# A change to a kernel

A Trainium2 kernel in Tile. Each change is traced through the code before it is run; then its result is given, and at the end why.

## The inputs

From the reference program:

~~~python
D_MODEL = 2048
BATCH = 1
SEQ = 256
DEPTH = 2
GRID_W = 64
CTX_LEN = 256
N_MIXERS = 4
NORM_EPS = 1e-6
POOL_WINDOWS = (2, 4, 8, 16)
POOL_GROUP = D_MODEL // len(POOL_WINDOWS)
NA_HEAD_DIM = 64
NA_HEADS = D_MODEL // NA_HEAD_DIM
NA_KH = 8
NA_KW = 16
ROPE_BASE = 10000.0
SG_CHUNK = 128
SG_WIDTH = D_MODEL
SG_GROUPS = 16
RW_HEAD_DIM = 64
RW_HEADS = D_MODEL // RW_HEAD_DIM
RW_DECAY_LORA = max(32, int(round(1.8 * D_MODEL ** 0.5 / 32)) * 32)
RW_ICLR_LORA = max(32, int(round(1.8 * D_MODEL ** 0.5 / 32)) * 32)
RW_GATE_LORA = max(32, int(round(0.6 * D_MODEL ** 0.8 / 32)) * 32)
RW_GN_EPS = 64e-5
D_FF = 5504
kernel_name = "hybrid_pool_natten_gmlp_rwkv7_dit"
~~~

The reference program's inputs, by name, type and shape:

~~~text
x: float32 [1, 256, 2048]
c: float32 [1, 2048]
ctx: float32 [1, 256, 2048]
c_ctx: float32 [2048]
norm1_g: float32 [2, 2048]
norm2_g: float32 [2, 2048]
w_mod: float32 [2, 2048, 12288]
b_mod: float32 [2, 12288]
ffn_w_gate: float32 [2, 2048, 5504]
ffn_w_up: float32 [2, 2048, 5504]
ffn_conv_w: float32 [2, 3, 5504]
ffn_conv_b: float32 [2, 5504]
ffn_w_down: float32 [2, 5504, 2048]
final_norm_g: float32 [2048]
pool_w: float32 [1, 4, 512, 512]
pool_b: float32 [1, 2048]
pool_scale: float32 [1, 2048]
na_w_qkv: float32 [1, 2048, 6144]
na_rpb: float32 [1, 32, 15, 31]
na_w_o: float32 [1, 2048, 2048]
sg_w_in: float32 [0, 2048, 4096]
sg_b_in: float32 [0, 4096]
sg_norm_g: float32 [0, 2048]
sg_w_s: float32 [0, 16, 128, 128]
sg_b_s: float32 [0, 16, 128]
sg_w_o: float32 [0, 2048, 2048]
rw_mu: float32 [0, 2, 6, 2048]
rw_w_rkv: float32 [0, 3, 2048, 2048]
rw_w0: float32 [0, 2, 2048]
rw_w1: float32 [0, 2, 2048, 96]
rw_w2: float32 [0, 2, 96, 2048]
rw_a0: float32 [0, 2, 2048]
rw_a1: float32 [0, 2, 2048, 96]
rw_a2: float32 [0, 2, 96, 2048]
rw_g1: float32 [0, 2048, 256]
rw_g2: float32 [0, 256, 2048]
rw_k_k: float32 [0, 2048]
rw_k_a: float32 [0, 2048]
rw_r_k: float32 [0, 32, 64]
rw_ln_g: float32 [0, 2048]
rw_ln_b: float32 [0, 2048]
rw_w_o: float32 [0, 2048, 2048]
~~~

## The kernel

This version passes the check below. Parts that the changes do not touch are left out, as marked.

~~~python
from contextlib import ExitStack
import numpy as np
import concourse.bass as bass
import concourse.tile as tile
from concourse import mybir
from concourse.masks import make_identity
from concourse._compat import with_exitstack
F32 = mybir.dt.float32
F32R = mybir.dt.float32r
AF = mybir.ActivationFunctionType
ALU = mybir.AluOpType
AX = mybir.AxisListType
PSUM = bass.MemoryType.PSUM
P = 128
D = 2048
KT = D // P
T = 256
F = 5504
NF = F // P
H = 32
W = 64
EPS = 1e-6
MASKED = -1.0e30
BAND = 160
NK = BAND + T
PAD = 8
POOL_WINDOWS = (2, 4, 8, 16)
NS = 8
NC = 6
LEAD = 18
RATE = 20
PMAX = 30
PACE = 3.5
NRH = 3
GATES = (16, 22)
_VEC = [
# ... lines 37 to 42 left out
_OFF = {}
# ... lines 44 to 47 left out
NVEC = _n
@with_exitstack
def kernel_body(ctx: ExitStack, tc: tile.TileContext, xT, cxT, wmod, wg, wu, wd, wp,
                         wq, wv, wo, vec, cc, rope, inv, strips, out):
    nc = tc.nc
    main = ctx.enter_context(tc.tile_pool(name="main", bufs=1))
    wst = ctx.enter_context(tc.tile_pool(name="wst", bufs=3))
    whp = ctx.enter_context(tc.tile_pool(name="whp", bufs=3))
    ap0 = ctx.enter_context(tc.tile_pool(name="ap0", bufs=1))
    pp = ctx.enter_context(tc.tile_pool(name="pp", bufs=1, space=PSUM))
    nbank = [None]
    def bank(tag, name):
        if tag == "d" and nbank[0] is not None:
            nbank[0] += 1
            if nbank[0] % 4 == 0:
                tag = "m"
        return pp.tile([P, 512], F32, tag=tag, bufs={"gu": 4, "d": 3, "m": 1}[tag], name=name)
    def flat(a):
        return a.rearrange("p s t -> p (s t)")
    vt = main.tile([P, NVEC], F32, name="vt")
    nc.sync.dma_start(vt, vec)
    def V(name):
        a, b = _OFF[name]
        return vt[:, a:b]
    ones = main.tile([P, P], F32, name="ones")
    nc.gpsimd.memset(ones, 1.0)
    minus_half = main.tile([P, 4], F32, name="minus_half")
    nc.gpsimd.memset(minus_half, -0.5)
    ident = main.tile([P, P], F32, name="ident")
    make_identity(nc, ident)
    sc2 = main.tile([P, KT, 2], F32, name="sc2")
    nc.sync.dma_start(sc2, cc)
    nc.scalar.activation(sc2, sc2, AF.Silu)
    hl = main.tile([P, KT, T], F32, name="hl")
# ... lines 82 to 84 left out
    RING = {"wst": 3, "wm": 2, "wa": 1}
    rooms = ["wst"] * 3 + ["wm"] * 2 + ["wa"]
    def lend(ks):
        rooms[:] = [r for r in rooms if r in RING or r in ks] + [k for k in ks if k not in rooms]
    def stage(name):
        r = rooms.pop(0)
        rooms.append(r)
        if r in RING:
            return wst.tile([P, 1024], F32, tag=r, bufs=RING[r], name=name)
        return ap0.tile([P, 1024], F32, tag=f"A{r}", name=name)
    LAST = [None]
    def load(src, cols, name):
        ts = []
        for j in range(0, cols, 1024):
            n = min(1024, cols - j)
            t = stage(f"{name}_{j}")
            LAST[0] = nc.sync.dma_start(t[:, :n], src(j, j + n)).ins
            ts.append((t, n))
        return ts
    def split(ts, name, share=0):
        parts = []
        for j, (t, n) in enumerate(ts):
# ... lines 107 to 109 left out
            hi = pool.tile([P, 1024], F32R, tag="wh", name=f"{name}h{j}")
            lo = pool.tile([P, 1024], F32R, tag="wl", name=f"{name}l{j}")
# ... lines 112 to 118 left out
        return parts
    def ld(src, name, share=0):
        return split(load(lambda a, b: src[:, a:b], 2048, name), name, share)
    modT = {}
    both = (0, 1)
    def by_row(ps, at):
        return ps.rearrange("p (i j c) -> p i c j", i=4, j=4)[:, :, at : at + 2, :]
    def finish_mod(l, ch, mt):
        which, q = divmod(ch, 4)
        mt2 = flat(mt)
        nc.vector.tensor_tensor(mt2, mt2, V(f"bm_{l}")[:, 8 * ch : 8 * ch + 8], op=ALU.add)
        if which in (1, 4):
            nc.vector.scalar_tensor_tensor(mt2, mt2, 1.0, V(f"g{1 if which == 1 else 2}_{l}")[:, 8 * q : 8 * q + 8],
                                           op0=ALU.add, op1=ALU.mult)
        modT[l, ch] = mt
    def mod_pe(chs, sc, pool):
        ps = bank("m", f"mod{chs[0]}")
        for c, ch in enumerate(chs):
            for g in range(4):
# ... lines 138 to 144 left out
                if ch == chs[-1] and g == 3:
                    ev = pool.tile([P, 512], F32, tag="t2", name=f"modev{ch}")
# ... lines 147 to 149 left out
        with tc.high_priority() if ch in (0, 4, 8, 16) else ExitStack():
# ... lines 151 to 153 left out
            for c, ch in enumerate(chs):
                r = main.tile([P, 4, 2], F32, name=f"modT0_{ch}")
                nc.vector.tensor_reduce(out=r, in_=by_row(p2, 2 * c), axis=AX.X, op=ALU.add)
                finish_mod(0, ch, r)
    m0 = main.tile([P, 4, 4, 2], F32, name="modT0")
    for q in range(4):
        modT[0, 20 + q] = m0[:, q]
    m1 = main.tile([P, 24, 4, 2], F32, name="modT1")
    for ch in range(24):
        modT[1, ch] = m1[:, ch]
    def mod_pieces(pool):
        sums = pool.tile([P, 32, 16], F32, name="modr")
# ... lines 166 to 168 left out
        def fold(acc, at, name):
            t = f0.tile([P, 512], F32, tag="t2", name=f"modu_{name}")
            nc.vector.transpose(t, acc)
            ins = nc.vector.tensor_reduce(out=sums[:, at], in_=t.rearrange("p (k r) -> p k r", r=32), axis=AX.X,
                                          op=ALU.add)
            folded[:] = [ins.ins]
        tags = ["wm"] * 2
        def staged(name):
            tags.append(tags.pop(0))
            if tags[-1] == "macc":
                return pool.tile([P, 1024], F32, tag="macc", bufs=1, name=name)
            return wst.tile([P, 1024], F32, tag="wm", bufs=RING["wm"], name=name)
        def sums_of(name):
            return wst.tile([P, 1024], F32, tag="wa", bufs=1, name=name).rearrange("p (s n) -> p s n", s=2)
# ... lines 183 to 216 left out
        def second_gates():
# ... lines 218 to 233 left out
            for k in range(0, KT, 2):
                t = staged(f"back{k}").rearrange("p (k s t) -> p k s t", k=2, s=2)
                nc.sync.dma_start(t, home[k // 4][:, k % 4 : k % 4 + 2])
                for kk in range(2):
                    for s in both:
                        v = (hc if s else hl)[:, k + kk, :]
                        nc.vector.scalar_tensor_tensor(v, v, M(0, 5, k + kk, s), t[:, kk, s, :], op0=ALU.mult, op1=ALU.add)
                yield 1.5
            tags.append("macc")
        def spread(lo, n, c, name):
            with tc.high_priority():
                ps = bank("d", name)
                nc.tensor.matmul(ps[:, : 16 * n], flat(quad), flat(sums[:, lo : lo + n]), start=True, stop=True)
            v = ps[:, : 16 * n].rearrange("p (c s i b) -> p c s i b", s=2 if c == 0 else 1, i=4, b=4)
            for b in range(4):
                own = slice(32 * b, 32 * b + 32)
                for s in both if c == 0 else (0,):
                    q = slice(c, c + (n // 2 if c == 0 else n))
                    nc.vector.tensor_tensor(m1[own, q, :, s], v[own, :, s, :, b], dup[0][own, q, :, s], op=ALU.add)
            s = slice(0, 2 if c == 0 else 1)
            q = m1[:, 4:8, :, s] if c == 0 else m1[:, 16:20, :, s]
            g = dup[1 if c == 0 else 2][:, :, :, s]
            nc.vector.scalar_tensor_tensor(q, q, 1.0, g, op0=ALU.add, op1=ALU.mult)
# ... lines 257 to 261 left out
        yield 0.5
        spread(0, 16, 0, "modt_a")
        spread(16, 16, 8, "modt_b")
        yield 0.5
    def M(l, which, k, s):
        return modT[l, which * 4 + k // 4][:, k % 4, s : s + 1]
    class Norm:
        def __init__(self, streams, pool, name, ends=1):
            self.streams, self.pool, self.name, self.ends = streams, pool, name, ends
            self.n = T * len(streams)
            self.acc = None
            self.last = []
            self.sq = {}
        def add(self, h_of, k, streams=None):
            if k not in self.sq:
                self.sq[k] = self.pool.tile([P, 512], F32, tag="t2", name=f"{self.name}q{k}")
                if k >= KT - self.ends:
                    self.last.append(self.sq[k])
            sq = self.sq[k]
            streams = streams or self.streams
            with self.urgent(k):
                for s in streams:
                    nc.scalar.activation(sq[:, T * s : T * s + T], h_of(s)[:, k, :], AF.Square)
                if self.acc is None:
                    self.acc = sq
                elif k < KT - self.ends:
                    q = slice(T * streams[0], T * streams[-1] + T)
                    nc.vector.tensor_tensor(self.acc[:, q], self.acc[:, q], sq[:, q], op=ALU.add)
        def urgent(self, k):
            return tc.high_priority() if self.ends > 1 and k >= KT - self.ends - 1 else ExitStack()
        def totals(self, js=None):
            js = js or range(self.n // P)
            nj = len(js)
            sqs = [self.acc] + self.last
            na = len(sqs)
            ps = bank("d", f"{self.name}s{js[0]}")
            for i, sq in enumerate(sqs):
                for j, at in enumerate(js):
                    nc.tensor.matmul(ps[:, na * j + i : na * j + i + 1], sq[:, P * at : P * at + P], ones[:, 0:1],
                                     start=True, stop=True)
            v = main.tile([P, 4], F32, name=f"{self.name}v{js[0]}")[:, :nj]
            nc.vector.tensor_reduce(out=v, in_=ps[:, 0 : na * nj].rearrange("p (j a) -> p j a", a=na), axis=AX.X, op=ALU.add)
            nc.vector.tensor_scalar(v, v, 1.0 / D, EPS, op0=ALU.mult, op1=ALU.add)
            return v
        def power(self, v):
            nc.gpsimd.tensor_tensor(v, v, minus_half[:, : v.shape[1]], op=ALU.pow)
        def spread(self, v, js, pb):
            dg = self.pool.tile([P, 512], F32, tag="t2", name=f"{self.name}d{js[0]}")
            for i, j in enumerate(js):
                nc.vector.tensor_scalar(dg[:, P * i : P * i + P], ident, v[:, j : j + 1], None, op0=ALU.mult)
            n = P * len(js)
            nc.tensor.matmul(pb[:, :n], ones, dg[:, :n], start=True, stop=True)
            return pb
        def rstd(self):
            v = self.totals()
            self.power(v)
            return self.spread(v, range(self.n // P), bank("d", f"{self.name}b"))
        def one(self, s):
            with tc.high_priority():
                v = self.totals(range(2 * s, 2 * s + 2))
                self.power(v)
                return self.spread(v, range(2), bank("d", f"{self.name}b{s}"))
    A = {}
    def normalise(l, which, h_of, streams, rstd, pool, ks=range(KT), keep=A):
        for k in ks:
            keep[k] = ap0.tile([P, 2, 2, T], F32R, tag=f"A{k}", name=f"A{k}_{l}_{which}")
        y = None
        for s, k in [(s, k) for s in streams for k in ks] if l else [(s, k) for k in ks for s in streams]:
            a = keep[k]
            if l or s == streams[0]:
                y = pool.tile([P, 2, T], F32, tag="t2", name=f"nrm{l}{which}{k}_{s}")
            if True:
                nc.vector.scalar_tensor_tensor(y[:, s], h_of(s)[:, k, :], M(l, which + 1, k, s),
                                               rstd[s] if type(rstd) is list else rstd[:, T * s : T * s + T],
                                               op0=ALU.mult, op1=ALU.mult)
                hi, lo, v = a[:, 0, s, :], a[:, 1, s, :], y[:, s]
                if l == 1 and s == 0:
                    hi, lo, v = by_column(hi), by_column(lo), v.rearrange("p (r c) -> p r c", c=W)
                nc.scalar.activation(hi, v, AF.Identity, bias=M(l, which, k, s))
                if l == 0 and k % 2 and k < 12:
                    nc.scalar.activation(y[:, s], y[:, s], AF.Identity, bias=M(l, which, k, s))
                    nc.gpsimd.tensor_tensor(a[:, 1, s, :], y[:, s], a[:, 0, s, :].bitcast(F32), op=ALU.subtract)
                    continue
                ins = nc.vector.scalar_tensor_tensor(lo, v, M(l, which, k, s), hi.bitcast(F32),
                                                     op0=ALU.add, op1=ALU.subtract)
            if l == 1 and (s, k) == (0, 1):
                hold[:] = [ins.ins]
    chunks = [list(range(f, min(f + 4, NF))) for f in range(0, NF, 4)]
    v_first = []
    dram = ctx.enter_context(tc.tile_pool(name="dram", bufs=1, space=bass.MemoryType.DRAM))
    band = [[dram.tile([4, P, BAND], F32, name=f"band{q}_{hb}") for hb in range(H // 4)] for q in range(2)]
    def band_pieces():
        for hb in range(H // 4):
            for q in range(2):
                for r in range(4):
                    rows = slice(W * (r % 2) + 32 * q, W * (r % 2) + 32 * q + 32)
                    a = 2 - 2 * (r // 2)
                    src = strips[4 * hb : 4 * hb + 4, rows, :].rearrange("h q (a c) -> h q a c", c=W)
                    dst = band[q][hb].rearrange("h (q r) (a c) -> h q r a c", r=4, a=4)
                    for h in range(4):
                        nc.sync.dma_start(dst[h, :, r], src[h, :, a : a + 4, 24 * q : 24 * q + 40])
                    yield
    moves = band_pieces()
    with ExitStack() as ph0:
        p0 = ph0.enter_context(tc.tile_pool(name="p0", bufs=1, reuse_waits="tile"))
        f0 = ph0.enter_context(tc.tile_pool(name="f0", bufs=6, reuse_waits="tile"))
        hc = p0.tile([P, KT, T], F32, name="hc")
        away = ph0.enter_context(tc.tile_pool(name="away", bufs=1, space=bass.MemoryType.DRAM))
        home = [away.tile([P, 4, 2, T], F32, name=f"home{g}") for g in range(4)]
        def h_of(s):
            return hc if s else hl
        def act_tile(name, dt):
            return f0.tile([P, 2, 512], dt, tag="act", bufs=7, name=name)
        PART = {}
        wsh = p0.tile([P, 2, NS, 2], F32, name="wsh")
        def late(f):
            res = []
            for q in range(2):
                if f < NC:
                    r = PART[f][:, q]
                    nc.gpsimd.tensor_tensor(r, r, late_norm[0], op=ALU.mult)
                else:
                    with ExitStack() as now:
                        if f == NC:
                            now.enter_context(tc.high_priority())
                        r = f0.tile([P, 512], F32, tag="t2", name=f"late{f}_{q}")
                        nc.vector.tensor_tensor(r, HELD[f, q], late_norm[0], op=ALU.mult)
                for s in both:
                    v = r[:, T * s : T * s + T]
                    nc.scalar.activation(v, v, AF.Identity, bias=wsh[:, q, f, s : s + 1])
                res.append(r)
            return res
        def gate0(f, pg, pu):
            g1 = f0.tile([P, 2, T], F32, tag="t2", name=f"g1_{f}")
            nc.scalar.activation(flat(g1), pg, AF.Identity, scale=V("cw1_0")[:, f : f + 1], bias=V("cb_0")[:, f : f + 1])
            pg3 = pg.rearrange("p (s t) -> p s t", s=2)
            nc.vector.scalar_tensor_tensor(g1[:, :, 1:T], pg3[:, :, 0 : T - 1], V("cw0_0")[:, f : f + 1],
# ... lines 399 to 401 left out
            sg = f0.tile([P, 512], F32, tag="t2", name=f"sg_{f}")
            nc.scalar.activation(sg, flat(g1), AF.Silu)
            nc.vector.tensor_tensor(sg, sg, pu, op=ALU.mult)
            if f == NS - 1:
                a = mp.tile([P, 2, 512], F32R, tag="macc", bufs=1, name=f"act_{f}")
# ... lines 407 to 410 left out
            nc.scalar.copy(a[0], sg)
            nc.vector.tensor_tensor(a[1], sg, a[0].bitcast(F32), op=ALU.subtract)
            return a, sg
        acts = {}
        HELD = {}
        late_norm = []
        with ExitStack() as phs:
            st = phs.enter_context(tc.tile_pool(name="st", bufs=2, reuse_waits="tile"))
            sc = st.tile([P, 32 * KT + 30], F32, bufs=1, name="sc")
            nc.gpsimd.memset(sc, 0.0)
            nc.vector.tensor_copy(sc[:, 30:].rearrange("p (k c) -> p k c", c=32)[:, :, 0:2], sc2)
            for g in range(4):
                nc.sync.dma_start(hl[:, 4 * g : 4 * g + 4, :], xT[:, 4 * g : 4 * g + 4, :])
                nc.sync.dma_start(hc[:, 4 * g : 4 * g + 4, :], cxT[:, 4 * g : 4 * g + 4, :])
            n1 = Norm(both, f0, "n1")
            for k in range(KT):
                n1.add(h_of, k)
            pr = n1.rstd()
            rs1 = st.tile([P, 512], F32, bufs=1, name="rs1")
            nc.scalar.copy(rs1, pr)
            n2 = Norm(both, p0, "n2")
            n2.acc = p0.tile([P, 512], F32, name="n2acc")
            nc.gpsimd.memset(n2.acc, 0.0)
            n2.pool = f0
            WP = T + 2 * PAD
            pads = []
            for j in range(2):
                t = st.tile([P, 2, WP], F32, bufs=1, name=f"pad{j}")
# ... lines 439 to 441 left out
            for j in range(2):
                t = st.tile([P, 158], F32, bufs=1, name=f"sh{j}")
                nc.gpsimd.memset(t, 0.0)
                shs.append(t)
            READY = set()
            shifted = []
            added = []
            def shifts(g):
                READY.add(g)
                v = shs[g % 2][:, 30:].rearrange("p (k c) -> p k c", c=32)
                shifted[:] = [nc.vector.tensor_copy(v[:, :, 0:2], modT[0, 12 + g]).ins]
            def mods():
                for g in range(4):
                    for chs in ([g, 4 + g], [8 + g], [16 + g], [12 + g]) if g else ([4], [0], [8], [16], [12]):
                        yield from mod_pe(chs, sc, f0)
                    shifts(g)
            pump0 = mods()
            done = [0]
            def need(n):
                while done[0] < n:
                    next(pump0, None)
                    done[0] += 1
            STEPS = (9, 9, 9, 9, 13, 13, 17, 17)
            def windows(pad, win, name):
                src, w = pad, 1
                while w < win:
                    n = WP - 2 * w + 1
                    if w == 1:
                        dst = st.tile([P, 2, WP], F32, tag="ws", name=name)[:, 0 : pad.shape[1]]
                    nc.vector.tensor_tensor(dst[:, :, :n], src[:, :, :n], src[:, :, w : w + n], op=ALU.add)
                    src, w = dst, 2 * w
                return src, PAD - win // 2
            def pooled(pf, pad, inv_t, win, name):
                src, o = windows(pad, win, name)
                for s in both:
                    nc.gpsimd.tensor_tensor(pf[:, s, :], src[:, s, o : o + T], inv_t, op=ALU.mult)
                nc.vector.tensor_tensor(pf, pf, pad[:, :, PAD : PAD + T], op=ALU.subtract)
            def parts_of(pf, k):
                ph = ap0.tile([P, 2, 2, T], F32R, tag=f"A{k}", name=f"ph{k}")
                nc.scalar.copy(ph[:, 0], pf)
                nc.vector.tensor_tensor(ph[:, 1], pf, ph[:, 0].bitcast(F32), op=ALU.subtract)
                return ph
            def pool_mm(ps, parts, pa, i, m):
                hi, lo = parts[i // 2]
                c = 512 * (i % 2) + P * m
                rh, rl = flat(pa[i][:, 0]), flat(pa[i][:, 1])
                nc.tensor.matmul(ps, hi[:, c : c + P], rh, start=(i == 0), stop=False)
                nc.tensor.matmul(ps, hi[:, c : c + P], rl, start=False, stop=False)
                nc.tensor.matmul(ps, lo[:, c : c + P], rh, start=False, stop=(i == 3))
            def mixer(g):
                win = POOL_WINDOWS[g]
                inv_t = st.tile([P, T], F32, bufs=1, tag="inv", name=f"inv{g}")
                nc.sync.dma_start(inv_t, inv[:, g, :])
                gsc = st.tile([P, 8], F32, bufs=1, name=f"gsc{g}")
                gbi = st.tile([P, 8], F32, bufs=1, name=f"gbi{g}")
                pa = []
                banks = []
                if g == 0:
                    z = ap0.tile([P, 1024], F32, tag="A6", name="z")[:, 0:T]
# ... lines 501 to 506 left out
                    for k in range(4):
                        if k % 2 == 0:
                            room = ap0.tile([P, 2, 2, T], F32, tag=f"A{4 + k // 2}", name=f"pf{k}")
# ... lines 510 to 529 left out
                for i in range(4 if g else 0):
                    k = 4 * g + i
                    pad = pads[k % 2]
                    y = f0.tile([P, 2, T], F32, tag="t2", name=f"py{k}")
# ... lines 534 to 537 left out
                    pf = f0.tile([P, 2, T], F32, tag="t2", name=f"pf{k}")
# ... lines 539 to 543 left out
                nc.vector.tensor_tensor(gsc, modT[0, 8 + g].rearrange("p i s -> p (i s)"), V("ps")[:, 8 * g : 8 * g + 8],
                                        op=ALU.mult)
                nc.vector.tensor_tensor(gbi, gsc, V("pb")[:, 8 * g : 8 * g + 8], op=ALU.mult)
                for m in range(4):
# ... lines 548 to 554 left out
                    y = f0.tile([P, 2, T], F32, tag="t2", name=f"pz{k}")
# ... lines 556 to 569 left out
                for i in range(4):
                    k = 4 * g + i
                    a = ap0.tile([P, 2, 2, T], F32R, tag=f"A{k}", name=f"Ad{k}")
# ... lines 573 to 584 left out
            def early_shifts(g, c, sh, ts):
# ... lines 586 to 597 left out
                if (g, c) == (3, 0):
                    sums[0] = flat(st.tile([P, 2, WP], F32, tag="ws", name="shlast"))[:, 0:512]
                nc.vector.tensor_tensor(sums[0], old, pw, op=ALU.add)
            def partial(g, sh, between):
                step = 0
                c = 0
# ... lines 604 to 671 left out
            BACK = {(2, 31): range(4, 8), (3, 9): range(8, 12), (3, 17): ()}
            for g in range(4):
# ... lines 674 to 677 left out
                F = {}
                rstd = n2.acc
                def between(half):
                    if g or half > 1:
                        with tc.issue_after(first_tile[0]) if (g, half) == (0, 2) else ExitStack():
                            need(min(20 * g + LEAD + RATE * (half + 1) // 32, 20 * g + LEAD + PMAX))
                    if (g, half) == (0, 4):
                        next(first)
                    if (g, half) in BACK:
                        lend(BACK[g, half])
                    if g == 3 and half == NRH:
                        n2.total = n2.totals()
                        n2.power(n2.total)
                    if g == 3 and half == NRH + 1:
                        nc.scalar.copy(rstd, n2.spread(n2.total, range(4), bank("d", "n2b")))
                        late_norm.append(rstd)
                    if todo and done[0] > todo[0] and half >= last[0] + 2:
                        last[0] = half
                        todo.pop(0)
                        next(mix)
                    k = (half - NRH - 1) // 2
                    if g == 3 and 0 <= k < 12 and (half - NRH) % 2:
                        with ExitStack() as behind:
                            for ins in shifted + added[-2:-1]:
                                behind.enter_context(tc.issue_after(ins))
                            normalise(0, 3, h_of, both, rstd, f0, range(k, k + 1), keep=F)
                    e = (half - 14) // 2
                    if g == 3 and half % 2 == 0 and 0 <= e < 8:
                        with tc.issue_after(LAST[0]):
                            nc.sync.dma_start(home[e // 2][:, :, e % 2], h_of(e % 2)[:, 4 * (e // 2) : 4 * (e // 2) + 4, :])
                    if g == 3 and half in GATES:
                        e = GATES.index(half)
                        acts[e], _ = gate0(e, *late(e))
                partial(g, shs[g % 2], between)
                for n in todo:
                    need(n)
# ... lines 714 to 717 left out
        whx = ph0.enter_context(tc.tile_pool(name="whx", bufs=1, reuse_waits="tile"))
        mp = ph0.enter_context(tc.tile_pool(name="mp", bufs=1, reuse_waits="tile"))
        quad = mp.tile([P, 4, 32], F32, name="quad")
# ... lines 721 to 726 left out
        def part():
            cost = next(pieces, 1e9)
            if cost == "scaled":
                scaled[0] = True
            elif cost == "kept":
                kept[0] = unscaled[0] > 0
            else:
                owed[0] -= cost
        def pump():
            rooms[:] = ["wst"] * 3
            owed[0] += PACE
            while owed[0] > 0.0 and not kept[0]:
                part()
        def gu_mm(ps, parts, ks):
            for k in ks:
                hi, lo = parts[k // 8]
                c = P * (k % 8)
                xh, xl = flat(A[k][:, 0]), flat(A[k][:, 1])
                nc.tensor.matmul(ps, hi[:, c : c + P], xh, start=(k == 0), stop=False)
                nc.tensor.matmul(ps, hi[:, c : c + P], xl, start=False, stop=False)
                nc.tensor.matmul(ps, lo[:, c : c + P], xh, start=False, stop=(k == KT - 1))
        def gu0(f):
            res = []
            both_parts = []
            for nm, wsrc in (("g", wg), ("u", wu)):
                parts = ld(wsrc[0, f], f"w{nm}0_{f}")
                if f > NS:
                    pump()
# ... lines 755 to 760 left out
            return res
        n3 = Norm(both, f0, "n3", 2)
        ready = []
        def by_stream(mg, parts, acts):
            n = len(acts)
            for s in both:
                for m in range(4):
                    k = 4 * mg + m
                    ps = bank("d" if s else "gu", f"d0_{s}_{k}")[:, :T]
                    own = slice(T * s, T * s + T)
                    for i in range(n):
                        hi, lo = parts[i // 2]
                        o = 512 * (i % 2) + P * m
                        xh, xl = (x[:, own] for x in acts[i])
                        nc.tensor.matmul(ps, hi[:, o : o + P], xh, start=(i == 0), stop=False)
                        nc.tensor.matmul(ps, hi[:, o : o + P], xl, start=False, stop=False)
                        nc.tensor.matmul(ps, lo[:, o : o + P], xh, start=False, stop=(i == n - 1))
                    with n3.urgent(k):
                        nc.vector.scalar_tensor_tensor(h_of(s)[:, k, :], ps, M(0, 5, k, s), h_of(s)[:, k, :],
                                                       op0=ALU.mult, op1=ALU.add)
                    n3.add(h_of, k, (s,))
                if s == 0:
                    ready.append(n3.one(0))
        def down0(c, fs, acts, after=None):
            n = len(fs)
            last = c == len(chunks) - 1
            while c > 2 and not scaled[0]:
                part()
            for mg in range(4):
                parts = split(load(lambda a, b: wd[0, mg, :, fs[0] + a // 512 : fs[0] + b // 512, :], 512 * n, f"wd0_{c}_{mg}"),
                              f"wd0_{c}_{mg}")
                if c > 0:
                    pump()
                if last and mg == 3:
                    by_stream(mg, parts, acts)
                for m in () if last and mg == 3 else range(4):
                    ps = bank("d", f"d0_{c}_{mg}_{m}")
                    for i in range(n):
                        hi, lo = parts[i // 2]
                        o = 512 * (i % 2) + P * m
                        xh, xl = acts[i]
                        nc.tensor.matmul(ps, hi[:, o : o + P], xh, start=(i == 0), stop=False)
                        nc.tensor.matmul(ps, hi[:, o : o + P], xl, start=False, stop=False)
                        nc.tensor.matmul(ps, lo[:, o : o + P], xh, start=False, stop=(i == n - 1))
                    k = 4 * mg + m
                    if last:
                        with n3.urgent(k):
                            for s in both:
                                nc.vector.scalar_tensor_tensor(h_of(s)[:, k, :], ps[:, T * s : T * s + T], M(0, 5, k, s),
                                                               h_of(s)[:, k, :], op0=ALU.mult, op1=ALU.add)
                        n3.add(h_of, k)
                    else:
                        y = f0.tile([P, 2, T], F32, tag="t2", name=f"dy{c}_{k}") if c else None
                        for s in both:
                            v = ps[:, T * s : T * s + T]
                            if c == 0:
                                nc.scalar.copy(h_of(s)[:, k, :], v)
                                continue
                            if scaled[0]:
                                nc.scalar.activation(y[:, s], v, AF.Copy, scale=M(0, 5, k, s))
                            else:
                                nc.scalar.copy(y[:, s], v)
                            nc.gpsimd.tensor_tensor(h_of(s)[:, k, :], h_of(s)[:, k, :], y[:, s], op=ALU.add)
                if after is not None:
                    after()
            unscaled[0] -= 1
            kept[0] = kept[0] and unscaled[0] > 0
        r6 = late(NC)
        normalise(0, 3, h_of, both, rstd, f0, range(12, KT))
        res = gu0(NS)
        acts[NC], sg = gate0(NC, *r6)
        rest = [e for e in range(NS) if e not in acts]
        def more():
            e = rest.pop(0) if rest else None
            if e is not None:
                acts[e], _ = gate0(e, *late(e))
        while rest and rest[0] < 4:
            more()
        down0(0, chunks[0], [acts[f] for f in chunks[0]], more)
        while rest:
            more()
        acts[NS], sg = gate0(NS, *res)
        for c, fs in enumerate(chunks):
            if c < 2:
                continue
            fs = [f for f in fs if f > NS]
            for f in fs:
                acts[f], sg = gate0(f, *gu0(f))
            down0(c - 1, chunks[c - 1], [acts[f] for f in chunks[c - 1]])
        prev = (len(chunks) - 1, chunks[-1], [acts[f] for f in chunks[-1]])
        down0(*prev)
        for _ in pieces:
            pass
        rooms.extend(["wm"] * 2 + ["wa"])
        extra.clear()
        ready.append(n3.one(1))
        rstd = [r[:, 0:T] for r in ready]
        _values(bank, nc, ld, A, wv, 0, lambda ks: normalise(1, 0, h_of, both, rstd, f0, ks), v_first)
        hold.clear()
    for _ in moves:
        pass
    tail = _attention(tc, ap0, bank, ld, A, M, hl, wq, wv, wo, rope, band, ident, v_first)
    with ExitStack() as ph2:
        f1 = ph2.enter_context(tc.tile_pool(name="f1", bufs=8, reuse_waits="tile"))
        whx = ph2.enter_context(tc.tile_pool(name="whx1", bufs=3, reuse_waits="tile"))
        extra.extend([whx] * 3)
        def h_lat(s):
            return hl
        n4 = Norm((0,), f1, "n4", 2)
        for k in range(KT):
            n4.add(h_lat, k)
        rstd = n4.one(0)
        B = {}
        def norm_b(ks):
            for k in ks:
                a = ap0.tile([P, 2, 2, T], F32R, tag=f"A{k}", name=f"B{k}")[:, 0]
                y = f1.tile([P, 512], F32, tag="t2", name=f"nrmB{k}")[:, 0:T]
                nc.vector.scalar_tensor_tensor(y, hl[:, k, :], M(1, 4, k, 0), rstd[:, 0:T], op0=ALU.mult, op1=ALU.mult)
                nc.scalar.activation(a[:, 0], y, AF.Identity, bias=M(1, 3, k, 0))
                if k % 2:
                    z = f1.tile([P, 512], F32, tag="t2", name=f"nrmBz{k}")[:, 0:T]
                    nc.scalar.activation(z, y, AF.Identity, bias=M(1, 3, k, 0))
                    nc.gpsimd.tensor_tensor(a[:, 1], z, a[:, 0].bitcast(F32), op=ALU.subtract)
                else:
                    ins = nc.vector.scalar_tensor_tensor(a[:, 1], y, M(1, 3, k, 0), a[:, 0].bitcast(F32),
                                                         op0=ALU.add, op1=ALU.subtract)
                B[k] = a
                if k == 9:
                    hold[:] = [ins.ins]
        def gu1(f):
            res = []
            pre = None
            if f == 0:
                pre = [load(lambda a, b: w[1, f][:, a:b], 2048, f"w{nm}1_{f}") for nm, w in (("g", wg), ("u", wu))]
                for q, ts in enumerate(pre):
                    first = split(ts[:1], f"w{q}1_{f}_0")
# ... lines 897 to 899 left out
                norm_b(range(KT))
            elif f == 2:
                hold.clear()
            for q, (nm, wsrc) in enumerate((("g", wg), ("u", wu))):
                parts = pre[q] if pre else ld(wsrc[1, f], f"w{nm}1_{f}", 2 if f % 4 > 1 else 0)
                ps = bank("gu", f"{nm}1_{f}")
                for j, (hi, lo) in enumerate(parts):
# ... lines 907 to 914 left out
        def gate1(f, banks):
            res = []
            for nm, ps in zip("gu", banks):
                e = f1.tile([P, 512], F32, tag="t2", name=f"e{nm}_{f}")[:, 0:T]
# ... lines 919 to 922 left out
            g1 = f1.tile([P, 512], F32, tag="t2", name=f"g1b_{f}")[:, 0:T]
            nc.scalar.activation(g1, pg, AF.Identity, scale=V("cw1_1")[:, f : f + 1], bias=V("cb_1")[:, f : f + 1])
            nc.vector.scalar_tensor_tensor(g1[:, 1:T], pg[:, 0 : T - 1], V("cw0_1")[:, f : f + 1],
                                           g1[:, 1:T], op0=ALU.mult, op1=ALU.add)
            nc.vector.scalar_tensor_tensor(g1[:, 0 : T - 1], pg[:, 1:T], V("cw2_1")[:, f : f + 1],
                                           g1[:, 0 : T - 1], op0=ALU.mult, op1=ALU.add)
            sg = f1.tile([P, 512], F32, tag="t2", name=f"sgb_{f}")[:, 0:T]
            nc.scalar.activation(sg, g1, AF.Silu)
            nc.vector.tensor_tensor(sg, sg, pu, op=ALU.mult)
            a = f1.tile([P, 2, T], F32R, tag="act", bufs=8, name=f"actb_{f}")
            nc.scalar.copy(a[:, 0], sg)
            nc.vector.tensor_tensor(a[:, 1], sg, a[:, 0].bitcast(F32), op=ALU.subtract)
            return a
        def final_gain(k):
            nc.scalar.activation(hl[:, k, :], hl[:, k, :], AF.Copy, scale=V("fg")[:, k : k + 1])
        n5 = Norm((0,), f1, "n5", 2)
        def down1(c, fs, acts, after=None):
            n = len(fs)
            last = c == len(chunks) - 1
            for mg in range(4):
                parts = split(load(lambda a, b: wd[1, mg, :, fs[0] + a // 512 : fs[0] + b // 512, :], 512 * n, f"wd1_{c}_{mg}"),
                              f"wd1_{c}_{mg}")
                for m in range(4):
                    ps = bank("d", f"d1_{c}_{mg}_{m}")
                    for i in range(n):
                        hi, lo = parts[i // 2]
                        o = 512 * (i % 2) + P * m
                        if last:
                            nc.tensor.matmul(ps[:, :T], hi[:, o : o + P], acts[i][:, 0], start=(i == 0), stop=False)
                            nc.tensor.matmul(ps[:, :T], hi[:, o : o + P], acts[i][:, 1], start=False, stop=False)
                            nc.tensor.matmul(ps[:, :T], lo[:, o : o + P], acts[i][:, 0], start=False, stop=(i == n - 1))
                            continue
                        nc.tensor.matmul(ps, hi[:, o : o + P], flat(acts[i]), start=(i == 0), stop=False)
                    for i in range(0 if last else n):
# ... lines 957 to 960 left out
                    if last:
                        with n5.urgent(k):
                            nc.vector.scalar_tensor_tensor(hl[:, k, :], ps[:, :T], M(1, 5, k, 0), hl[:, k, :],
                                                           op0=ALU.mult, op1=ALU.add)
# ... lines 965 to 967 left out
                    else:
                        y = f1.tile([P, 2, T], F32, tag="t2", name=f"dy1_{c}_{k}")
                        nc.scalar.activation(flat(y), ps, AF.Copy, scale=M(1, 5, k, 0))
                        for q in range(2):
                            nc.gpsimd.tensor_tensor(hl[:, k, :], hl[:, k, :], y[:, q], op=ALU.add)
                    if after is not None and 4 * mg + m == 1:
                        after()
        prev = None
        for c, fs in enumerate(chunks):
            acts = []
            def gate(f, banks):
                acts.append(gate1(f, banks))
            for f in fs:
                banks = gu1(f)
                if prev is None or f != fs[-1]:
                    gate(f, banks)
            if prev is not None:
                down1(*prev, lambda: gate(f, banks))
            prev = (c, fs, acts)
        down1(*prev)
        rstd = n5.one(0)
        for k in range(KT - 4, KT):
            final_gain(k)
        rs = f1.tile([P, 2, T], F32, tag="t2", name="rs5")
        nc.scalar.copy(rs[:, 0], rstd[:, 0:T])
        for j, (a, b) in enumerate(((0, 4), (4, 6), (6, 8), (8, 12), (12, 16))):
            v = hl[:, a:b, :]
            if j == 0:
                nc.gpsimd.tensor_tensor(v, v, rs[:, 0:1, :].broadcast_to([P, b - a, T]), op=ALU.mult)
            else:
                nc.vector.tensor_tensor(v, v, rstd[:, 0:T].unsqueeze(1).broadcast_to([P, b - a, T]), op=ALU.mult)
        for a, b in ((4, 6), (6, 8), (8, 12), (0, 4), (12, 16)):
            nc.sync.dma_start(out[:, a:b, :], hl[:, a:b, :])
def by_column(a):
    return a.rearrange("p (c r) -> p r c", r=T // W)
def _values(bank, nc, ld, A, wv, g, before, pv):
    pv.extend(bank("gu", f"v{g}_{i}") for i in range(4))
    for kg in range(4):
        parts = ld(wv[g, kg], f"wv{g}_{kg}")
        if before is not None:
            before(range(4 * kg, 4 * kg + 4))
        for i in range(4):
            for kk in range(4):
                k = 4 * kg + kk
                hi, lo = parts[kk // 2]
                c = 512 * (kk % 2)
                s, o = divmod(i, 2)
                xh = A[k][:, 0, s, P * o : P * o + P]
                xl = A[k][:, 1, s, P * o : P * o + P]
                nc.tensor.matmul(pv[i], xh, hi[:, c : c + 512], start=(k == 0), stop=False)
                nc.tensor.matmul(pv[i], xh, lo[:, c : c + 512], start=False, stop=False)
                nc.tensor.matmul(pv[i], xl, hi[:, c : c + 512], start=False, stop=(k == KT - 1))
def _attention(tc, ap0, bank, ld, A, M, hl, wq, wv, wo, rope, band, ident, v_first):
    nc = tc.nc
    def hi_of(k):
        return A[k][:, 0].rearrange("p s t -> p (s t)")
    def lo_of(k):
        return A[k][:, 1].rearrange("p s t -> p (s t)")
    with ExitStack() as es:
        op = es.enter_context(tc.tile_pool(name="op", bufs=1, reuse_waits="tile"))
        at = es.enter_context(tc.tile_pool(name="at", bufs=2, reuse_waits="tile"))
        rp = op.tile([P, 2, T], F32, name="rp")
        raw = at.tile([P, 2, T], F32, tag="sb", bufs=3, name="rope_rows")
        nc.sync.dma_start(raw, rope)
        for j in range(2):
            nc.gpsimd.tensor_copy(by_column(rp[:, j, :]), raw[:, j, :].rearrange("p (r c) -> p r c", c=W))
        sts = []
        for j in range(2):
            t = op.tile([P, NK], F32, name=f"bias{j}")
            nc.gpsimd.memset(t, 0.0)
            sts.append(t)
        pts = []
        for j in range(2):
            t = op.tile([P, 4, T], F32, name=f"pt{j}")
            nc.gpsimd.memset(t, 0.0)
            pts.append(t)
        qzs = []
        for j in range(2):
            t = op.tile([P, 2, T], F32R, name=f"qz{j}")
            nc.gpsimd.memset(t.bitcast(F32), 0.0)
            qzs.append(t)
        O = {}
        perm = list(range(16, 32)) + list(range(16))
        def rot(x, name):
            sh = at.tile([P, T], F32, tag="rot", bufs=1, name=name)
            nc.vector.stream_shuffle(sh, x, perm)
            nc.gpsimd.tensor_tensor(sh, sh, rp[:, 1, :], op=ALU.mult)
            nc.vector.tensor_tensor(x, x, rp[:, 0, :], op=ALU.mult)
            nc.vector.tensor_tensor(x, x, sh, op=ALU.add)
        def v_group(g):
            if g == 0:
                pv = v_first
            else:
                pv = []
                _values(bank, nc, ld, A, wv, g, None, pv)
            v = at.tile([P, 4, 512], F32, tag="v", name=f"vt{g}")
            for i in range(4):
                nc.scalar.copy(v[:, i, :], pv[i])
            return v
        KEYS = {}
        def kq_tile(m):
            kparts = ld(wq[KT + m], f"wk{m}")
            qparts = ld(wq[m], f"wq{m}")
            ps = bank("gu", f"k{m}")
            for k in range(KT):
# ... lines 1073 to 1079 left out
            kt = at.tile([P, 512], F32, tag="kt", bufs=1, name=f"kt{m}")
            nc.scalar.copy(kt, ps)
            rot(kt[:, :T], f"rk{m}")
            ks = at.tile([P, 2, 512], F32R, tag="ks", name=f"ks{m}")
            for b in range(2):
                own, other = slice(64 * b, 64 * b + 64), slice(64 - 64 * b, 128 - 64 * b)
                nc.scalar.copy(ks[own, b, :], kt[own])
                nc.vector.tensor_tensor(ks[other, b, :], kt[own], ks[own, b, :].bitcast(F32), op=ALU.subtract)
            ps = bank("gu", f"q{m}")
            for j, (hi, lo) in enumerate(qparts):
# ... lines 1090 to 1098 left out
            qt = at.tile([P, T], F32, tag="qt", bufs=1, name=f"qt{m}")
# ... lines 1100 to 1102 left out
            qd = at.tile([P, 2, T], F32R, tag="qd", name=f"qd{m}")
# ... lines 1104 to 1111 left out
        def scores(m, b, r):
# ... lines 1113 to 1115 left out
            rows = at.tile([P, 4, 40], F32, tag="rows", name=f"rows{h}_{r}")
# ... lines 1117 to 1123 left out
            sb = at.tile([P, 512], F32, tag="sb", bufs=3, name=f"sb{h}_{r}")[:, :NK]
            nm = at.tile([P, 1], F32, tag="nm", name=f"nm{h}_{r}")
            nc.vector.tensor_tensor_reduce(
                out=sb, in0=ps[:, :NK], in1=bias, scale=-1.0, scalar=3.0e38, op0=ALU.add, op1=ALU.min, accum_out=nm)
            sm = at.tile([P, 1], F32, tag="sm", name=f"sm{h}_{r}")
# ... lines 1129 to 1132 left out
        def turned(m, b, r, sb, pt):
            pT = bank("d", f"pT{2 * m + b}_{r}")
            for j, c in enumerate((BAND, BAND + P, 32) if r else (0, BAND, BAND + P)):
                nc.tensor.transpose(pT[:, P * j : P * j + P], sb[:, c : c + P], ident)
            nc.vector.tensor_copy(pt[:, r : r + 3, P * r : P * r + P], pT[:, : 3 * P].rearrange("p (j q) -> p j q", j=3))
            if r:
                nc.vector.transpose(pt[96:128, 0, 128:160], sb[0:32, 0:32])
            else:
                nc.vector.transpose(pt[0:32, 3, 96:128], sb[96:128, 128:160])
        def attend(m, v, vc):
            def finish():
                po = bank("d", f"o{m}")
                for j, i, q in ((1, 2, slice(0, T)), (2, 3, slice(0, T)), (0, 0, slice(0, BAND)), (3, 1, slice(T - BAND, T))):
                    for b in range(2):
                        c = vc + 64 * b
                        nc.tensor.matmul(po[64 * b : 64 * b + 64, q], v[:, i, c : c + 64], pts[b][:, j, q],
                                         start=(j == 1), stop=(j == 3), tile_position=(0, 64 * b))
                O[m] = op.tile([P, T], F32, name=f"O{m}")
                nc.scalar.copy(O[m].rearrange("p (r c) -> p r c", c=W), by_column(po[:, :T]))
# ... lines 1152 to 1167 left out
        def step():
            while queue:
                try:
                    next(queue[0])
                    return
                except StopIteration:
                    queue.pop(0)
# ... lines 1175 to 1184 left out
        X = {}
        def x_tile(k):
            a = ap0.tile([P, 2, 2, T], F32R, tag=f"A{k}", name=f"oA{k}")[:, 0]
            nc.scalar.copy(a[:, 0], O[k])
            nc.vector.tensor_tensor(a[:, 1], O[k], a[:, 0].bitcast(F32), op=ALU.subtract)
            X[k] = a
        def o_mm(ps, parts, ks, last=False):
            for k in ks:
                hi, lo = parts[k // 8]
# ... lines 1194 to 1204 left out
        def o_end(ps, m):
            for q in range(1 if m == KT - 1 else 2):
                ins = nc.vector.scalar_tensor_tensor(hl[:, m, :], ps[:, T * q : T * q + T], M(1, 2, m, 0), hl[:, m, :],
                                                     op0=ALU.mult, op1=ALU.add)
            return ins.ins
# ... lines 1210 to 1239 left out
def _cm(v):
    v = np.asarray(v)
    v = v.reshape(v.shape[:-1] + (v.shape[-1] // P, P))
    return np.moveaxis(v, -1, 0)
# ... lines 1244 to 1259 left out
def _strips(rpb):
    col = np.arange(W)
    start = np.clip(col - 8, 0, W - 16)
    ok = (col[None, :] >= start[:, None]) & (col[None, :] < start[:, None] + 16)
    dc = np.clip(col[None, :] - col[:, None], -15, 15) + 15
    dr = np.arange(6)[None, :] + 5 - np.arange(2)[:, None]
    s = rpb[:, dr[:, None, :, None], dc[None, :, None, :]]
    s = np.where(ok[None, None, :, None, :], s, np.float32(MASKED))
    return np.ascontiguousarray(s.reshape(H, P, 6 * W))
def kernel(**inputs):
    import concourse.bacc as _bacc
    from concourse.bass_utils import run_bass_kernel_spmd as _run
    I = {k: np.asarray(v) for k, v in inputs.items()}
# ... lines 1273 to 1275 left out
    def put(name, a):
        s, e = _OFF[name]
        vec[:, s:e] = a.reshape(P, e - s)
    def twice(v):
        return np.repeat(_cm(v).reshape(P, -1, 1), 2, axis=2)
# ... lines 1281 to 1290 left out
    def cols(w):
        n = w.shape[-1] // P
        return asc(w.reshape(KT, P, n, P).transpose(2, 1, 0, 3)).reshape(n, P, KT * P)
    def groups(w):
        n = w.shape[-1] // 512
        return asc(w.reshape(4, 4, P, n, 512).transpose(3, 0, 2, 1, 4)).reshape(n, 4, P, 2048)
# ... lines 1297 to 1306 left out
        "wv": groups(qkv[:, 2 * D :]),
# ... lines 1308 to 1311 left out
    aps = {k: nc.dram_tensor(k, a.shape, mybir.dt.from_np(a.dtype), kind="ExternalInput").ap() for k, a in arrays.items()}
    out = nc.dram_tensor("out", (P, KT, T), F32, kind="ExternalOutput").ap()
# ... lines 1314 to 1319 left out
~~~

## The check

Each version is built for the chip and then run in the instruction-level simulator with its race detector on. The run must end, and the outputs must be finite and agree with the reference within bounds. A version can fail by a data race, a semaphore race, a deadlock, NaN or inf, wrong values, a read of memory that it has not written, or a refusal by the build. The simulator fills memory that was never written with NaN and refuses most reads of bytes that still belong to an earlier tile. Tile gives a tile its slot at its first write; tiles of one tag take their slots in the order in which the code first writes them, while other ready work may be reordered; a deadlock over slots is found when the kernel is built. The race detector takes semaphore waits and drains, with what follows from them, as order. Queue order serves between TensorE's matmuls and transposes, except in the row-tile case below; on another engine it does not order a compute instruction's write after an earlier compute instruction's read, whatever the distance. It also counts as data races, when nothing orders them, two engines on one PSUM bank and 32-partition quadrant, reads included; two matmuls from different row tiles of one tiling mode into one bank and quadrant; and two Pool instructions in which different Q7 cores both read or both write the same 16 partitions, the cores being counted from each operand's start partition. A wait on an engine's compute instruction covers its earlier compute instructions. Most reads of SBUF or PSUM bytes last written under another tensor's name are refused, padding included.

## Change 1, to the kernel above

~~~diff
--- before.py
+++ after.py
@@ -330,20 +330,19 @@
             a = keep[k]
             if l or s == streams[0]:
                 y = pool.tile([P, 2, T], F32, tag="t2", name=f"nrm{l}{which}{k}_{s}")
-            if True:
-                nc.vector.scalar_tensor_tensor(y[:, s], h_of(s)[:, k, :], M(l, which + 1, k, s),
-                                               rstd[s] if type(rstd) is list else rstd[:, T * s : T * s + T],
-                                               op0=ALU.mult, op1=ALU.mult)
-                hi, lo, v = a[:, 0, s, :], a[:, 1, s, :], y[:, s]
-                if l == 1 and s == 0:
-                    hi, lo, v = by_column(hi), by_column(lo), v.rearrange("p (r c) -> p r c", c=W)
-                nc.scalar.activation(hi, v, AF.Identity, bias=M(l, which, k, s))
-                if l == 0 and k % 2 and k < 12:
-                    nc.scalar.activation(y[:, s], y[:, s], AF.Identity, bias=M(l, which, k, s))
-                    nc.gpsimd.tensor_tensor(a[:, 1, s, :], y[:, s], a[:, 0, s, :].bitcast(F32), op=ALU.subtract)
-                    continue
-                ins = nc.vector.scalar_tensor_tensor(lo, v, M(l, which, k, s), hi.bitcast(F32),
-                                                     op0=ALU.add, op1=ALU.subtract)
+            nc.vector.scalar_tensor_tensor(y[:, s], h_of(s)[:, k, :], M(l, which + 1, k, s),
+                                           rstd[s][:, 0:T] if type(rstd) is list else rstd[:, T * s : T * s + T],
+                                           op0=ALU.mult, op1=ALU.mult)
+            hi, lo, v = a[:, 0, s, :], a[:, 1, s, :], y[:, s]
+            if l == 1 and s == 0:
+                hi, lo, v = by_column(hi), by_column(lo), v.rearrange("p (r c) -> p r c", c=W)
+            nc.scalar.activation(hi, v, AF.Identity, bias=M(l, which, k, s))
+            if l == 0 and k % 2 and k < 12:
+                nc.scalar.activation(y[:, s], y[:, s], AF.Identity, bias=M(l, which, k, s))
+                nc.gpsimd.tensor_tensor(a[:, 1, s, :], y[:, s], a[:, 0, s, :].bitcast(F32), op=ALU.subtract)
+                continue
+            ins = nc.vector.scalar_tensor_tensor(lo, v, M(l, which, k, s), hi.bitcast(F32),
+                                                 op0=ALU.add, op1=ALU.subtract)
             if l == 1 and (s, k) == (0, 1):
                 hold[:] = [ins.ins]
     chunks = [list(range(f, min(f + 4, NF))) for f in range(0, NF, 4)]
@@ -774,13 +773,18 @@
                         xh, xl = (x[:, own] for x in acts[i])
                         nc.tensor.matmul(ps, hi[:, o : o + P], xh, start=(i == 0), stop=False)
                         nc.tensor.matmul(ps, hi[:, o : o + P], xl, start=False, stop=False)
-                        nc.tensor.matmul(ps, lo[:, o : o + P], xh, start=False, stop=(i == n - 1))
+                        ins = nc.tensor.matmul(ps, lo[:, o : o + P], xh, start=False, stop=(i == n - 1))
                     with n3.urgent(k):
                         nc.vector.scalar_tensor_tensor(h_of(s)[:, k, :], ps, M(0, 5, k, s), h_of(s)[:, k, :],
                                                        op0=ALU.mult, op1=ALU.add)
                     n3.add(h_of, k, (s,))
+                    if s and m == 2:
+                        with tc.high_priority(), tc.issue_after(ins.ins):
+                            ready.append(n3.spread(v, range(2), bank("d", "n3b0")))
                 if s == 0:
-                    ready.append(n3.one(0))
+                    with tc.high_priority():
+                        v = n3.totals(range(2))
+                        n3.power(v)
         def down0(c, fs, acts, after=None):
             n = len(fs)
             last = c == len(chunks) - 1
@@ -853,9 +857,22 @@
             pass
         rooms.extend(["wm"] * 2 + ["wa"])
         extra.clear()
-        ready.append(n3.one(1))
-        rstd = [r[:, 0:T] for r in ready]
-        _values(bank, nc, ld, A, wv, 0, lambda ks: normalise(1, 0, h_of, both, rstd, f0, ks), v_first)
+        def before(ks):
+            for s in both if ks[0] else (0,):
+                normalise(1, 0, h_of, (s,), ready, f0, ks)
+        def between(i, kk, ins):
+            with tc.high_priority(), tc.issue_after(ins):
+                if (i, kk) == (0, 0):
+                    v = n3.totals(range(2, 4))
+                    n3.power(v)
+                    ready.append(v)
+                elif (i, kk) == (1, 0):
+                    ready.append(n3.spread(ready.pop(), range(2), bank("d", "n3b1")))
+                else:
+                    return
+            if i:
+                normalise(1, 0, h_of, (1,), ready, f0, range(4))
+        _values(bank, nc, ld, A, wv, 0, before, v_first, between)
         hold.clear()
     for _ in moves:
         pass
@@ -1000,7 +1017,7 @@
             nc.sync.dma_start(out[:, a:b, :], hl[:, a:b, :])
 def by_column(a):
     return a.rearrange("p (c r) -> p r c", r=T // W)
-def _values(bank, nc, ld, A, wv, g, before, pv):
+def _values(bank, nc, ld, A, wv, g, before, pv, between=None):
     pv.extend(bank("gu", f"v{g}_{i}") for i in range(4))
     for kg in range(4):
         parts = ld(wv[g, kg], f"wv{g}_{kg}")
@@ -1016,7 +1033,9 @@
                 xl = A[k][:, 1, s, P * o : P * o + P]
                 nc.tensor.matmul(pv[i], xh, hi[:, c : c + 512], start=(k == 0), stop=False)
                 nc.tensor.matmul(pv[i], xh, lo[:, c : c + 512], start=False, stop=False)
-                nc.tensor.matmul(pv[i], xl, hi[:, c : c + 512], start=False, stop=(k == KT - 1))
+                ins = nc.tensor.matmul(pv[i], xl, hi[:, c : c + 512], start=False, stop=(k == KT - 1))
+                if between is not None and kg == 0:
+                    between(i, kk, ins.ins)
 def _attention(tc, ap0, bank, ld, A, M, hl, wq, wv, wo, rope, band, ident, v_first):
     nc = tc.nc
     def hi_of(k):
~~~

### Trace

1. The diff, hunk by hunk.
- Hunk 1 (`normalise`): `if True:` is removed and the body dedented; `rstd[s]` becomes `rstd[s][:, 0:T]`, since `ready` itself, which holds whole `[P, 512]` PSUM tiles, is now passed.
- Hunk 2 (`by_stream`): `n3.one(0)` is split. `totals(range(2))` and `power` stay after stream 0; `spread` moves to s=1, m=2, into `bank("d", "n3b0")`, under `issue_after`. Touches tags "d" and "t2".
- Hunk 3 (end of layer 0): `n3.one(1)` and the `rstd` list go. `before` calls `normalise` once per stream; `between` runs stream 1's totals, power and spread (`n3s2`, `n3b1`, tag "d") and then `normalise(..., (1,), ..., range(4))`. Touches tags `A{k}`, "t2", and the dict `A`.
- Hunks 4 and 5 (`_values`): new argument `between`, called after each matmul triple when kg == 0. Banks `pv[0..3]`, tag "gu".

2. Hunk 1. `spread` writes `pb[:, :n]` with `n = P * len(js)` = 256, and `rstd[s][:, 0:T]` reads columns 0..255. These are the columns that `r[:, 0:T]` gave before. The only PSUM tensor input of that VectorE instruction is this one. The dedent keeps the `continue` in the same loop. Nothing changes in value.

3. Hunk 2, names and data. Is `v` defined at s=1, m=2? The `if s == 0:` block after the m loop assigns it within the same call of `by_stream`, so it is. `v` is `main.tile(name="n3v0")[:, :2]`, written by `tensor_reduce`, `tensor_scalar` and the GpSimd `pow` in SBUF. `spread` reads `v[:, 0:1]` and `v[:, 1:2]`. `totals` reads `sq[:, 0:128]` and `sq[:, 128:256]` of `acc`, `sq[14]` and `sq[15]`, all written by the stream 0 `add` calls.

4. Hunk 2, "d" slots (bufs 3). The order of first writes is `n3s0`, `d0_1_12`, `d0_1_13`, `d0_1_14`, `n3b0`, `d0_1_15`, `n3s2`, `n3b1`. `n3s0` frees after its `tensor_reduce`, and each `d0_1_k` after its `scalar_tensor_tensor`. `n3b0` stays live until stream 0 of k=15 is normalised. `n3s2` is short, and `n3b1` is long. At most two long tiles plus one short make 3, which fits. The lines that set `nbank[0]` are left out, and with them any diversion to "m".

5. Hunk 2, `issue_after(ins.ins)`. On TensorE the block traces one matmul, `ones` against `dg`, which goes behind the last matmul of `d0_1_14`. That matmul does not depend on `spread`, so the edge closes no cycle.

6. Hunk 3, `ready` by hand. After `by_stream` it is `[n3b0]`. At kg=0, `ks = range(0, 4)` and `ks[0]` = 0, so `before` uses `(0,)` and reads only `ready[0]`. At (0,0) it becomes `[n3b0, v]`. At (1,0), `pop()` returns `v` and the append gives `[n3b0, n3b1]`. Every other (i, kk) returns inside the `with`. `ready[1]` is first read after (1,0), when it is the bank. `totals(range(2, 4))` reads columns 256..511, written by the stream 1 `add` calls, which all come earlier.

7. Hunk 3, what `normalise` allocates. Its first lines are `for k in ks: keep[k] = ap0.tile([P, 2, 2, T], F32R, tag=f"A{k}", name=f"A{k}_{l}_{which}")`, with `keep=A`. This runs on every call, whatever `streams` is. `ap0` has `bufs=1`, so each tag has one slot of 2·2·256·4 = 4096 bytes. The passing code called it once per `ks` with `both`. The new code calls it once per stream, so each k gets two tiles. Call them a_k (stream 0 call) and a'_k (stream 1 call). The writes are `a[:, 0, s, :]` and `a[:, 1, s, :]`, so a_k gets only s=0 and a'_k only s=1. The second call overwrites `A[k]`.

8. kg=0 by hand. `before` makes a_0..a_3 and writes their s=0 halves. For i=0, `s, o = divmod(0, 2)` = (0, 0), and kk=0..3 read `A[k][:, 0, 0, 0:128]` and `A[k][:, 1, 0, 0:128]` of a_0..a_3, which are written. For i=1, kk=0, (s, o) = (0, 1) reads a_0 columns 128..255, also written. Then `between(1, 0, ...)` reaches `if i:` and calls `normalise(1, 0, h_of, (1,), ready, f0, range(4))`, which rebinds `A[0..3]` to a'_0..a'_3 and writes only s=1. The next trip, i=1, kk=1, evaluates `xh = A[1][:, 0, 0, 128:256]` on a'_1. No line writes the s=0 half of a'_1. Those bytes were last written as a_1. kk=2 and kk=3 read a'_2 and a'_3 the same way.

9. Does a slot deadlock come first? The first write of a'_k needs a_k released. The readers of a_k are the matmuls at i=0 (and i=1, kk=0 for a_0), plus the `hi.bitcast(F32)` read in its own `lo` instruction. All precede the first reader of a'_k in program order, and none depends on a'_k. The a'_k write also needs `n3b1`, whose matmul sits behind (1,0), which needs only a_0 and the weights. Since `A[k]` is rebound, no later instruction holds a_k, so the release comes and no cycle forms in the printed lines.

10. kg=1 and kg=3 by hand. `ks[0]` = 4, so both streams run as two calls. a_4..a_7 are written in s=0 and read only by their own `lo` instruction, then a'_4..a'_7 take the slots and are written in s=1. The matmul at i=0, kk=0 reads `A[4][:, 0, 0, 0:128]` from a'_4, which is unwritten under that tile. kg=3 repeats this for k=12..15. `_attention` later reads `hi_of(k)` and `lo_of(k)`, both streams flattened, from the same half-written tiles; the matmul lines of `kq_tile` are left out.

11. Could the shared name excuse the read? Both tiles carry the name `A1_1_0` and share one slot, so the stale bytes hold the right numbers physically. They remain two `tile()` calls with a release between them, and the check refuses most reads of bytes that still belong to an earlier tile. The printed lines do not show how the builder treats a repeated name, and the Trainium skill does not say.

12. "t2" pressure (`f0`, bufs 6). `acc`, `sq[14]` and `sq[15]` stay live until `totals(range(2, 4))` at (0,0), later than before. Three slots remain for `dg` and the `y` tiles of k=0..3, each freed after its `hi` and `lo` instructions. Those depend on `n3b0`, `hl`, the modulation and the release of the older `A{k}` tiles, not on the stream 1 totals, so the ring keeps turning.

13. `hold`. `(s, k) == (0, 1)` still occurs in the first call, with `ins` assigned just above. Its use in `split` is left out. If it queues later weight splits behind that instruction, the instruction needs, of `n3b0` and `n3b1`, only `n3b0`, which comes from `by_stream`.

14. Hunks 4 and 5. `start=(k == 0)` opens each `pv[i]` in its own bank, and `stop` is unchanged. The inserted matmuls of `totals` and `spread` write other tiles, of tag "d", so they clear no written-bits in `pv`. `v_group` passes no `between`, and its calls act as before.

15. Weighing. Steps 2 to 6, 9 and 12 to 14 close on printed lines. Steps 7, 8 and 10 give a fault that is fixed at trace time and so holds on every schedule: reads of the stream 0 half of a tile that received only stream 1. The first is expected at kg=0, i=1, kk=1, on `A[1][:, 0, 0, 128:256]`. A refusal at build time or a slot deadlock through left-out lines is possible but not shown, and ranks lower. The forecast is a refused read of bytes that still belong to the earlier tile of tag `A1`.

Verdict before the run: it reads memory that it has not written, or goes out of bounds (chance of passing: 6 in 100).

### Result

The version read memory that it had not written, or went out of bounds.

~~~text
RuntimeError: Attempt to read data for sbuf tensor A1_1_0_13181 (id: 1810) accessed memory that's potentially conflicting with
  - A1_1_0_13130 (line 327, id: 1800)
~~~

## Trying a fix

Steps 7 and 8 found it. The refused read is of `A1_1_0_13181` (id 1810), their second tile of tag `A1`; `A1_1_0_13130` (line 327, id 1800) is their first. A repair has to give both stream calls one tile per k.

~~~diff
--- before.py
+++ after.py
@@ -325,5 +325,6 @@
     def normalise(l, which, h_of, streams, rstd, pool, ks=range(KT), keep=A):
         for k in ks:
-            keep[k] = ap0.tile([P, 2, 2, T], F32R, tag=f"A{k}", name=f"A{k}_{l}_{which}")
+            if streams[0] == 0:
+                keep[k] = ap0.tile([P, 2, 2, T], F32R, tag=f"A{k}", name=f"A{k}_{l}_{which}")
         y = None
         for s, k in [(s, k) for s in streams for k in ks] if l else [(s, k) for k in ks for s in streams]:
~~~

Every printed call for stream 1 alone follows a call for stream 0 on the same k, so it fills the other half of that tile, while calls with `both` allocate as before. All sixteen k are covered. The new risk is a slot deadlock: `n3b0` and `n3b1` now live together sooner, and the hidden `nbank` lines could send both to the single bank `m`. The printed counts fit, so passing is likely. Chance of passing: 85 in 100.

The patched version passed the check.

The run confirms the cure on every printed path: both stream calls now fill one tile, with no added order, and nothing of the change is given up. It was not run on a chip. The forecast's "now live together sooner" is false: the change writes both banks later than the passing kernel did, and the patch moves neither. Its fear about bank `m` guesses at the left-out `nbank` lines.

## Why change 1 failed

The rule is the check's: most reads of bytes that still belong to an earlier tile are refused, this one among them, and a second `tile()` call on a one-slot tag makes a new tile on the same bytes, whose parts that it has not written still belong to the first. The allocation line also stands in the passing kernel, where one call with `both` wrote all four quarters of one tile.

On a chip the one slot would likely still hold the right stream 0 values, provided that each read came after the first tile's writes; this was not run.

The trace in hindsight. The forecast was right. Steps 7 and 8 decided it, and they hold. The result settles step 11: the two tiles get different suffixes, so the repeated name excuses nothing. It also settles step 9, since the build found no slot deadlock. Step 10 is the same fault for k=4..15, and the patched version does not have it. Step 4 rested on the left-out setting of `nbank[0]`. Step 13 rested on the use of `hold`, which no printed line shows, in `split` or elsewhere; the patched version passed with both as they are.

To carry over. When one call of a helper that allocates a tile and fills it is split into several calls that each fill a part, check whether the allocation runs again on every call and rebinds the name that later readers use. List which parts each tile receives and compare them with the parts read from it.
